# A change to a kernel

A Trainium2 kernel in raw Bass for eight cores. Each change is traced through the code before it is run; then its result is given, and at the end why.

## The inputs

From the reference program:

~~~python
D_MODEL = 1024
BATCH = 4
SEQ = 4096
DEPTH = 1
CHUNK = 64
N_META = 16
Q_BLOCK = 128
D_CONV = 512
CONV_WIDTH = 31
N_HEADS = 8
QK_NOPE = 64
QK_ROPE = 32
V_HEAD = 64
D_ATTN = N_HEADS * V_HEAD
Q_LORA = 384
KV_LORA = 256
ROPE_THETA = 10000.0
D_MIX = D_CONV + D_ATTN
D_IN = 2 * D_CONV + Q_LORA + KV_LORA + QK_ROPE
D_FF = 2816
FFN_CONV_WIDTH = 3
EPS = 1e-6
NEG = -1e30
def setup_inputs(seed: int = 0) -> dict:
    key = jax.random.key(seed)
    ks = jax.random.split(key, 24)
    f32 = jnp.float32
    def nrm(k, shape, scale):
        return jax.random.normal(k, shape, f32) * scale
    def gain(k, shape):
        return 1.0 + 0.02 * jax.random.normal(k, shape, f32)
    L = DEPTH
    return {
        'x': jax.random.normal(ks[0], (BATCH, SEQ, D_MODEL), f32),
        'meta_tokens': nrm(ks[1], (N_META, D_MODEL), 1.0),
        'mix_norm_g': gain(ks[2], (L, D_MODEL)),
        'w_in': nrm(ks[3], (L, D_MODEL, D_IN), D_MODEL ** -0.5),
        'q_norm_g': gain(ks[4], (L, Q_LORA)),
        'w_uq': nrm(ks[5], (L, Q_LORA, N_HEADS * (QK_NOPE + QK_ROPE)), Q_LORA ** -0.5),
        'kv_norm_g': gain(ks[6], (L, KV_LORA)),
        'w_ukv': nrm(ks[7], (L, KV_LORA, N_HEADS * (QK_NOPE + V_HEAD)), KV_LORA ** -0.5),
        'conv_w': nrm(ks[8], (L, CONV_WIDTH, D_CONV), CONV_WIDTH ** -0.5),
        'conv_b': nrm(ks[9], (L, D_CONV), 0.02),
        'conv_ln_g': gain(ks[10], (L, D_CONV)),
        'conv_ln_b': nrm(ks[11], (L, D_CONV), 0.02),
        'conv_out_g': gain(ks[12], (L, D_CONV)),
        'attn_out_g': gain(ks[13], (L, D_ATTN)),
        'w_out': nrm(ks[14], (L, D_MIX, D_MODEL), D_MIX ** -0.5),
        'ffn_norm_g': gain(ks[15], (L, D_MODEL)),
        'w_ffn_up': nrm(ks[16], (L, D_MODEL, 2 * D_FF), D_MODEL ** -0.5),
        'ffn_conv_w': nrm(ks[17], (L, FFN_CONV_WIDTH, 2 * D_FF), FFN_CONV_WIDTH ** -0.5),
        'ffn_conv_b': nrm(ks[18], (L, 2 * D_FF), 0.02),
        'w_ffn_down': nrm(ks[19], (L, D_FF, D_MODEL), D_FF ** -0.5),
        'final_norm_g': gain(ks[20], (D_MODEL,)),
    }
~~~

## The kernel

This version passes the check below. Parts that the changes do not touch are left out, as marked.

~~~python
import numpy as np
import ml_dtypes
from contextlib import ExitStack
import concourse.bass as bass
import concourse.mybir as mybir
from concourse.bass_utils import run_bass_kernel_spmd
F32 = mybir.dt.float32
BF = mybir.dt.bfloat16
AF = mybir.ActivationFunctionType
ALU = mybir.AluOpType
D = 1024
SEG = 512
SEGW = SEG + 2
NQ = 4 * SEGW
HALO = 32
NOWN = 2048
NPRE = 2048
NMETA = 16
NK = NPRE + NMETA + NOWN
KOWN = NPRE + NMETA
EPS = 1e-6
SCALE = 96 ** -0.5
NEGM = -30000.0
V_GOUT = 0
V_CB = 8
V_LG = V_CB + 16
V_LB = V_LG + 16
V_FW = V_LB + 16
V_FB = V_FW + 132
NV = V_FB + 44
class Arena:
    def __init__(self, nc, lo=16512, hi=229344):
        self.nc = nc
        self.lo = lo
        self.hi = hi
        self.n = 0
    def _size(self, shape, dt):
        n = 1
        for x in shape[1:]:
            n *= x
        b = n * (2 if dt == BF else 4)
        return (b + 31) // 32 * 32
    def up(self, name, shape, dt=F32):
        sz = self._size(shape, dt)
        off = self.lo
        self.lo += sz
        assert self.lo <= self.hi, ("SBUF overflow", name, self.lo, self.hi)
        self.n += 1
        return self.nc.alloc_sbuf_tensor_at("%s_%d" % (name, self.n), list(shape), dt, offset=off)
    def down(self, name, shape, dt=F32):
        sz = self._size(shape, dt)
        self.hi -= sz
        assert self.lo <= self.hi, ("SBUF overflow", name, self.lo, self.hi)
        self.n += 1
        return self.nc.alloc_sbuf_tensor_at("%s_%d" % (name, self.n), list(shape), dt, offset=self.hi)
def blocks_of(n, bs=128):
    return [(r, min(bs, n - r)) for r in range(0, n, bs)]
def build():
    nc = bass.Bass("TRN2", target_bir_lowering=False)
    es = ExitStack()
    def dram(name, shape, dt=F32, out=False):
        return nc.dram_tensor(name, list(shape), dt, kind="ExternalOutput" if out else "ExternalInput")
# ... lines 63 to 70 left out
    maskq_d = dram("maskq", [17, NQ], BF)
    ident_d = dram("ident", [128, 128], BF)
    cpat_d = dram("cpat", [128, 164], BF)
    wtab_d = dram("wtab", [128, 16, 36])
# ... lines 75 to 88 left out
    h1_d = nc.dram_tensor("h1_spill", [NOWN, D], F32, kind="Internal")
    A = Arena(nc)
    ident = A.up("ident", [128, 128], BF)
    cpat = A.up("cpat", [128, 164], BF)
    identf = A.up("identf", [128, 128])
# ... lines 94 to 97 left out
    stat1 = A.up("stat1", [128, 34 * 3])
    statu = A.up("statu", [128, 50 * 3])
    statc = A.up("statc", [128, 3, 34])
    statf = A.up("statf", [128, 18 * 3])
# ... lines 102 to 109 left out
    ps = es.enter_context(nc.psum_tensor("ps", [128, 8, 512], F32))
    psb = ps.bitcast(BF)
    mark_persist = A.lo
    ckvnT = A.up("ckvnT", [128, 2, NK], BF)
    mark_krot = A.lo
    krotT = A.up("krotT", [32, NK], BF)
    A.lo = mark_krot
    ropeq = A.up("ropeq", [128, 4, SEGW])
# ... lines 118 to 124 left out
    R = A.up("R", [128, 16, 4, 136], BF)
    def rg(g):
        return g % 4 * 4 + g // 4
    mark_R = A.lo
    T = A.up("T", [128, 16, 36, 32], BF)
# ... lines 130 to 141 left out
    junk = A.up("junk", [128, D], BF)
    junku = A.up("junku", [128, 384], BF)
    nbs = [A.up("nb%d" % i, [128, D], BF) for i in range(2)]
    nTs = [A.up("nT%d" % i, [128, 8, 512], BF) for i in range(3)]
    latkv = [A.up("latkv%d" % i, [128, 256], BF) for i in range(2)]
    latq = [A.up("latq%d" % i, [128, 384], BF) for i in range(2)]
    krot_sb = [A.up("krotsb%d" % i, [128, 32], BF) for i in range(2)]
    rtmp = A.up("rtmp", [128, 4, 16])
    sig_sb = [A.up("sig%d" % i, [128, 512]) for i in range(2)]
# ... lines 151 to 155 left out
    NX = len(xts)
# ... lines 157 to 212 left out
    def sem(name):
        return es.enter_context(nc.semaphore(name))
    def other_block(n):
        return (xp_d, n * 128, 128, "other", n, n * 128, None, n, None)
    def own_block(n):
        return (xw_d, n * 128, 128, "own", n, KOWN + n * 128, n * 128, 17 + n, 1 + n)
# ... lines 219 to 236 left out
    def units_of(b):
        return [n for n in (kv_at.get(b), q_at.get(b)) if n is not None]
    at_block = {(blk[3], blk[4]): b for b, blk in enumerate(B1)}
    NT_SLOT = [0, 1, 2, 1]
    GL = []
# ... lines 242 to 248 left out
    GLU_OF_SEG = [4, 8, 12, 20]
    GLU_OF_HALO = 16
    NWGLU = [4, 6, 7, 9, 10, 12, 13, 15]
    def nT_of(b):
        _, _, nb, kind, n = B1[b][:5]
        if kind == "own":
            return nTs[NT_SLOT[n // 4]][:, :, n % 4 * 128:n % 4 * 128 + nb]
        if kind == "halo":
            return nTs[0][:, :, 0:nb]
        return nTp[n % 2][:, :, 0:nb]
    def nT_readers(b):
        _, _, _, kind, n = B1[b][:5]
        if kind == "other" and n >= 2:
            return units_of(at_block["other", n - 2])[-1] + 1, 0
        if kind == "halo":
            return units_of(at_block["own", 3])[-1] + 1, 4
        if (kind, n) == ("own", 12):
            return units_of(at_block["own", 7])[-1] + 1, 8
        return 0, 0
    def on_dve(b):
        return b < 14 and b % 2 == 1
    def n_dve(b):
        return sum(on_dve(x) for x in range(b))
    def n_act(b):
        return b - n_dve(b)
# ... lines 274 to 297 left out
    s_nTb = sem("nT_copied_dve")
    s_plat = sem("lat_product")
    s_usq = sem("lat_squared")
    s_ume = sem("lat_mean_eps")
    s_urc = sem("lat_rstd")
    s_rope = sem("krot_parts")
    s_lat = sem("lat_normed")
    s_pltr = sem("lat_transposed")
    s_latT = sem("latT_copied")
    s_pglu = sem("glu_product")
    s_sig = sem("glu_sigmoid")
    s_glu = sem("glu_done")
    END1 = [(s_nT, n_act(NB1)), (s_nTb, n_dve(NB1)), (s_latT, NU1), (s_lat, NU1), (s_glu, 20), (s_pltr, NU1), (s_pglu, 20), (s_nb, NB1)]
    CU = [(s, v) for s in range(3) for v in range(4)] + [(3, -1)] + [(3, v) for v in range(4)]
    STAT_AFTER = {5: 0, 9: 1, 12: 2}
    TURN_AFTER = {7: 0, 11: 1, 14: 2}
    s_ysp = sem("conv_squared_pool")
    def on_pool(x):
        return CU[x][1] in (1, 3)
    def squares(x, pool):
        return sum(on_pool(y) == pool for y in range(x + 1))
    def slot_free(s, v):
        return (4 * s + v - 6) // 4 + 1
# ... lines 321 to 342 left out
    def last_conv_unit(s):
        return max(x for x, cu in enumerate(CU) if cu[0] == s)
    def tok_cols(tile, halo, kc, k, r):
        return halo[:, kc, :] if k < 0 else tile[:, kc, k * SEG + r:k * SEG + r + 128]
# ... lines 347 to 354 left out
    def key_unit(pr, c0, eng):
        return ("K", pr, c0, NMETA if c0 == NPRE else SEG, eng)
    def value_unit(pr, i):
        return ("V", pr, v_sets[i], NMETA if i == 4 else 128, "dve")
    def query_unit(h, k):
        return ("Q", h, k, 8 if k < 0 else SEG, "dve")
# ... lines 361 to 384 left out
    def evictions(un):
        return 1 if un[0] in ("V", "S", "N") or (un[0] == "Q" and un[2] < 0) else 2 if un[0] == "K" else 3
# ... lines 387 to 399 left out
    def slot_units(h, k):
        return [x for x in attention_units(h) if x[2] == k]
    def slot_supply(pr, h, k, eng):
        return [key_unit(pr, k * SEG, eng), query_unit(h, k), key_unit(pr, KOWN + k * SEG, eng), value_unit(pr, k), value_unit(pr, 5 + k)]
# ... lines 404 to 457 left out
    NG, NE = len(gidx), len(eidx)
    bank7_before = {u: bank7[i - 1] for i, u in enumerate(bank7) if i >= 1}
    def needed(un):
        _, h, k, grp, first, last = un
        tiles = {(m[0] // SEG * SEG if m[0] < NPRE else NPRE if m[0] == NPRE else KOWN + (m[0] - KOWN) // SEG * SEG) for m in grp}
        us = [supply_of[("K", h // 2, c0)] for c0 in tiles] + [supply_of[("Q", h, k)]]
        return (max([act_at[x] for x in us if x in act_at], default=0), max([kv_at3[x] for x in us if x in kv_at3], default=0),
                max(q_at3[x] for x in us if x in q_at3))
    def needed_values(un):
        return max(kv_at3[supply_of[("V", un[1] // 2, m[2] if un[0] == "H" else m[3])]] for m in un[3])
# ... lines 468 to 482 left out
    NSP = [5, 6, 5]
    NPROD = len(nprod_at)
    DOWN_BANK = [4, 0, 2, 6]
    def up_bank(m):
        return 2 * ((m + 1) % 3)
    UPU = [(j, k) for j in range(22) for k in range(4)]
# ... lines 489 to 524 left out
    def sp_phases(e, s, n0, count):
        if n0 == 0:
            e.wait_ge(s_glu, GLU_OF_SEG[s])
        for n in range(n0, n0 + count):
            f, gm = n // 4, n % 4
            e.dma_start(R[f * 32:f * 32 + 32, 4 * gm:4 * gm + 4, s, 8:136], uT[gm * 32:gm * 32 + 32, :, s, f, :]).then_inc(s_rel[s], 16)
    def sp_program(e):
        e.dma_start(xts[0][:], xp_d.ap()[0:128, :]).then_inc(s_x[0], 16)
        e.dma_start(gin[:], gin_d.ap()).then_inc(s_gin, 16)
        e.dma_start(ident[:], ident_d.ap()).then_inc(s_ident, 16)
        for b, (src, row, nb, kind, n, kcol, wcol, ck, cq) in enumerate(B1):
            if b >= NX:
                e.wait_ge(s_nb, b - NX + 1)
            if b >= 1:
                e.dma_start(xts[b % NX][:nb], src.ap()[row:row + nb, :]).then_inc(s_x[b % NX], 16)
            if b == 2:
                e.dma_start(gkv[:], gkv_d.ap()).then_inc(s_gains, 16)
# ... lines 542 to 562 left out
        for i in range(4):
            e.dma_start(KTs[i][64:96, :], krotT[:, :]).then_inc(s_msk, 16)
            for (r0, r1) in ((0, 16), (16, 17)):
                e.dma_start(KTs[i][96 + r0:96 + r1, :], maskk_d.ap()[r0:r1, :]).then_inc(s_msk, 16)
# ... lines 567 to 627 left out
    def pool_root(e, s):
        e.wait_ge(s_var, s + 1 if s < 3 else 5)
        if s == 3:
            e.tensor_tensor(lnh[:, 8:12], lnh[:, 4:8], mhalf[0:4, 0:1].broadcast_to([4, 4]), ALU.pow).then_inc(s_lrh, 1)
            e.wait_ge(s_lrh, 1)
        e.tensor_tensor(lns[:, 8:12], lns[:, 4:8], mhalf[:, 0:1].broadcast_to([128, 4]), ALU.pow).then_inc(s_lrs, 1)
        e.wait_ge(s_lrs, s + 1)
    def pool_program(e):
# ... lines 636 to 639 left out
        for t in range(STEPS1):
            b = t - 6
            if 0 <= b < NB1:
                nb = B1[b][2]
                for n in units_of(b):
                    e.wait_ge(s_usq, n + 1)
                    e.tensor_scalar(statu[:nb, 3 * n + 1:3 * n + 2], statu[:nb, 3 * n:3 * n + 1], EPS, None, ALU.add).then_inc(s_ume, 1)
                    e.wait_ge(s_ume, n + 1)
                    e.tensor_tensor(statu[:nb, 3 * n + 2:3 * n + 3], statu[:nb, 3 * n + 1:3 * n + 2], mhalf[:nb, 0:1], ALU.pow).then_inc(s_urc, 1)
            b = t - 1
            if 0 <= b < NB1:
# ... lines 651 to 686 left out
        for u in sorted(list(q_at3) + [s_at[s] - 10.5 for s in s_at] + [s_at[3] + 2.5, min(gidx) + 0.25]):
# ... lines 688 to 711 left out
            QT = QTs[h % 4]
# ... lines 713 to 733 left out
            e.wait_ge(s, v)
        for t in range(NF1 + 4):
            n = t
            if n < NF1:
                nb = F1B[n][2]
                e.wait_ge(s_oms, n + 1)
                e.tensor_tensor(statc[:nb, 2, 17 + n:18 + n], statc[:nb, 1, 17 + n:18 + n], mhalf[:nb, 0:1], ALU.pow).then_inc(s_orstd, 1)
            n = t - 3
            if 0 <= n < NF1:
                nb = F1B[n][2]
                e.wait_ge(s_hms, n + 1)
                e.tensor_tensor(statf[:nb, 3 * n + 2:3 * n + 3], statf[:nb, 3 * n + 1:3 * n + 2], mhalf[:nb, 0:1], ALU.pow).then_inc(s_hrc, 1)
        for m in range(88):
            j, k = UPU[m]
            if k == 0:
                if j == 0:
                    e.wait_ge(s_pmix, 2 * NF1)
                    for i in range(3):
                        e.wait_ge(s_spill[i], 64 * NSP[i])
                    e.wait_ge(s_pn2, NF1)
                    e.wait_ge(s_hsq, NF1)
                e.dma_start(wdn[:, j, :], wdn_d.ap()[:, j, :], max_dma_last_dim=8192).then_inc(s_wdn, 16)
            e.wait_ge(s_sg, m + 1)
            e.wait_ge(s_tap, 4 * m + 4)
            e.tensor_tensor(actT[:, j, k, 0:SEG - 2], sgs[m % 2][:, 0:SEG - 2], accs[m % 3][1][:, 2:SEG], ALU.mult).then_inc(s_act, 1)
            if k == 3 and j + 4 < 22:
                e.wait_ge(s_pux, j + 1)
                e.dma_start(wups[j % 4][:], wup_d.ap()[j + 4], max_dma_last_dim=8192).then_inc(s_wup[j % 4], 16)
        for n in range(16):
            e.wait_ge(s_dms, n + 1)
            e.tensor_tensor(statd[:, 3 * n + 2:3 * n + 3], statd[:, 3 * n + 1:3 * n + 2], mhalf[:, 0:1], ALU.pow).then_inc(s_drc, 1)
    def pe_stage1(e):
        e.wait_ge(s_ident, 16)
        glu_at = {gl[5]: m for m, gl in enumerate(GL)}
        for t in range(STEPS1):
            b = t - 7
            if 0 <= b < NB1:
                nb = B1[b][2]
                for n in units_of(b):
                    _, kind, k = U1[n]
                    tb = 2 + n % 2
                    e.wait_ge(s_lat, n + 1)
                    if n >= 2:
                        e.wait_ge(s_latT, n - 1)
                    if kind == "kv":
                        e.transpose(psb[:, tb, 0:nb], latkv[k % 2][:nb, 0:128], ident[:nb, :nb])
                        e.transpose(psb[:, tb, 128:128 + nb], latkv[k % 2][:nb, 128:256], ident[:nb, :nb])
                        e.transpose(psb[0:32, tb, 256:256 + nb], krot_sb[k % 2][:nb, 0:32], ident[:nb, :nb]).then_inc(s_pltr, 1)
                    else:
                        e.transpose(psb[:, tb, 0:nb], latq[k % 2][:nb, 0:128], ident[:nb, :nb])
                        e.transpose(psb[:, tb, 128:128 + nb], latq[k % 2][:nb, 128:256], ident[:nb, :nb])
                        e.transpose(psb[:, tb, 256:256 + nb], latq[k % 2][:nb, 256:384], ident[:nb, :nb]).then_inc(s_pltr, 1)
            if t in glu_at:
                m = glu_at[t]
                nT, last, i, k, ntok, _ = GL[m]
                e.wait_ge(s_nT, n_act(last + 1))
                e.wait_ge(s_nTb, n_dve(last + 1))
                if m == 0:
                    e.wait_ge(s_wglu, 128)
                if m >= 1:
                    e.wait_ge(s_glu, m)
                for kc in range(8):
                    e.matmul(ps[:, 6, 0:ntok], win[:, kc, i * 128:(i + 1) * 128], nT[:, kc, 0:ntok], start=(kc == 0), stop=(kc == 7))
                for kc in range(8):
                    mm = e.matmul(ps[:, 7, 0:ntok], win[:, kc, 512 + i * 128:512 + (i + 1) * 128], nT[:, kc, 0:ntok], start=(kc == 0), stop=(kc == 7))
                mm.then_inc(s_pglu, 1)
                if m >= 17:
                    pe_conv_unit(e, m - 17)
            b = t - 5
            if 0 <= b < NB1:
                nb, nT = B1[b][2], nT_of(b)
                if b == 0:
                    e.wait_ge(s_wkv, 16)
                if on_dve(b):
                    e.wait_ge(s_nTb, n_dve(b + 1))
                else:
                    e.wait_ge(s_nT, n_act(b + 1))
                for n in units_of(b):
                    _, kind, k = U1[n]
                    bank = 4 + n % 2
                    if n >= 2:
                        e.wait_ge(s_lat, n - 1)
                    if kind == "q" and k == 0:
                        e.wait_ge(s_wq, 16)
                    lo, w = (1408, 288) if kind == "kv" else (1024, 384)
                    for kc in range(8):
                        mm = e.matmul(ps[:nb, bank, 0:w], nT[:, kc, :], win[:, kc, lo:lo + w], start=(kc == 0), stop=(kc == 7))
                    mm.then_inc(s_plat, 1)
            b = t - 3
            if 0 <= b < NB1:
                nb = B1[b][2]
                e.wait_ge(s_nb, b + 1)
                if b >= 2:
                    if on_dve(b - 2):
                        e.wait_ge(s_nTb, n_dve(b - 1))
                    else:
                        e.wait_ge(s_nT, n_act(b - 1))
                for kc in range(8):
                    mm = e.transpose(psb[:, b % 2, kc * 128:kc * 128 + nb], nbs[b % 2][:nb, kc * 128:(kc + 1) * 128], ident[:nb, :nb])
                mm.then_inc(s_ptr, 1)
    def pe_conv_unit(e, x):
        s, v = CU[x]
        if x == 0:
            e.wait_ge(s_nT, n_act(NB1))
            e.wait_ge(s_nTb, n_dve(NB1))
            e.wait_ge(s_relh, 16 * 16)
        if x == 2:
            e.wait_ge(s_latT, NU1)
        if x == 4:
            e.wait_ge(s_lat, NU1)
        if v == 0:
            e.wait_ge(s_rel[s], 16 * 16)
        if s == 0:
            e.wait_ge(s_T, 4 * v + 4)
        if x >= 5:
            e.wait_ge(s_y, x - 4)
        if v < 0:
            for g in range(16):
                for m in range(1, 9):
                    mm = e.matmul(ps[:, x % 5, g * 4:g * 4 + 4], T[:, g, 4 * m:4 * m + 4, :].rearrange("p a b -> p (a b)"), R[:, rg(g), :, m - 1],
                                  start=(g == 0 and m == 1), stop=(m == 8), skip_group_check=True)
        else:
            for gi in range(4):
                g = 4 * v + gi
                for m in range(9):
                    mm = e.matmul(ps[:, x % 5, gi * 128:gi * 128 + 128], T[:, g, 4 * m:4 * m + 4, :].rearrange("p a b -> p (a b)"), R[:, rg(g), s, m:m + 128],
                                  start=(gi == 0 and m == 0), stop=(m == 8), skip_group_check=True)
        mm.then_inc(s_pcv, 1)
    def pe_stats(e, s):
        x = last_conv_unit(s)
        e.wait_ge(s_ybf, x + 1)
        e.wait_ge(s_ysq, squares(x, False))
        e.wait_ge(s_ysp, squares(x, True))
        if s >= 1:
            e.wait_ge(s_wm, s)
            e.wait_ge(s_var, s)
        for (c0, full, halo) in ((0, ybf, ybh), (4, ysq, ysh)):
            for g in range(16):
                mm = e.matmul(ps[:, 6, c0:c0 + 4], full[:, (4 * s + g // 4) % 6, g % 4, :], phase_mean, start=(c0 == 0 and g == 0), stop=(g == 15), skip_group_check=True)
            if s == 3:
                for g in range(16):
                    mm = e.matmul(ps[0:4, 6, 8 + c0:12 + c0], halo[:, g, :], phase_mean, start=False, stop=(g == 15), skip_group_check=True)
        mm.then_inc(s_pstat, 1)
    def pe_turn(e, s):
        e.wait_ge(s_wm, s + 1 if s < 3 else 5)
        e.wait_ge(s_wr, s + 1)
        e.wait_ge(s_idf, 1)
        for z in range(2):
            mm = e.transpose(ps[:, 7, 132 * z:132 * z + 128], wide[:, z, :], identf[:])
            if s == 3:
                mm = e.transpose(ps[:, 7, 132 * z + 128:132 * z + 132], wideh[:, z, :], identf[0:4, 0:4])
        return mm
    def pe_stage2(e):
        for x in range(3, 17):
            pe_conv_unit(e, x)
            if x in STAT_AFTER:
                if x == 5:
                    e.wait_ge(s_cpat, 16)
                    e.wait_ge(s_plat, NU1)
                    e.wait_ge(s_glu, 20)
                pe_stats(e, STAT_AFTER[x])
# ... lines 895 to 899 left out
    def pe_attention(e):
# ... lines 901 to 903 left out
        for t in range(len(U3) + 4):
            u = t
            if u in nprod_at:
                un = U3[u]
                if u in slot:
                    r = slot[u]
                    bank = 2 * (r % 3)
                    if r >= 3:
                        v = slot_user[r - 3]
# ... lines 913 to 916 left out
                else:
                    bank = 7
                    if u not in bank7_before:
                        e.wait_ge(s_mr, 3)
# ... lines 921 to 926 left out
                if un[0] == "K":
                    _, pr, c0, n, eng = un
                    for kc in range(2):
                        mm = e.matmul(ps[:, bank, 0:n], wk[:, kc, pr * 128:(pr + 1) * 128], ckvnT[:, kc, c0:c0 + n], start=(kc == 0), stop=(kc == 1))
                    mm.then_inc(s_prod, 1)
                elif un[0] == "V":
                    _, pr, vs, nk, eng = un
                    for i, bi in enumerate(vs):
                        for kc in range(2):
                            mm = e.matmul(ps[:nk, bank, i * 128:(i + 1) * 128], ckvnT[:, kc, v_cols[bi]:v_cols[bi] + nk], wv[:, kc, pr * 128:(pr + 1) * 128],
                                          start=(i == 0 and kc == 0), stop=(kc == 1), skip_group_check=True)
                    mm.then_inc(s_prod, 1)
# ... lines 939 to 949 left out
                else:
                    _, h, k, n, eng = un
                    for kc in range(3):
                        qin = cqnH[:, kc, :] if k < 0 else cqnT[:, kc, k * SEG:(k + 1) * SEG]
                        mm = e.matmul(ps[:, bank, 0:n], wuq[:, kc, h, :], qin, start=(kc == 0), stop=(kc == 2))
                    mm.then_inc(s_prod, 1)
            elif u in gidx:
# ... lines 957 to 968 left out
                KT, QT = KTs[h % 4], QTs[h % 4]
# ... lines 970 to 1019 left out
    def pe_mix(e):
# ... lines 1021 to 1023 left out
        for t in range(NF1 + 4):
            n = t
            if n < NF1:
# ... lines 1027 to 1029 left out
                for i in range(4):
                    src = ohal[:, i * 128:(i + 1) * 128] if n == 0 else otok[:, n - 1, i * 128:(i + 1) * 128]
                    mm = e.transpose(psb[:, 7, i * 128:i * 128 + nb], src, ident[:nb, :nb])
                mm.then_inc(s_potr, 1)
            n = t - 2
# ... lines 1035 to 1048 left out
            if 0 <= n < NF1:
# ... lines 1050 to 1053 left out
                for kc in range(8):
                    mm = e.transpose(psb[:, 6, kc * 128:kc * 128 + nb], n2s[n % 2][:nb, kc * 128:(kc + 1) * 128], ident[:nb, :nb])
                mm.then_inc(s_pn2, 1)
            if t >= NF1 + 1:
                pe_up_unit(e, t - NF1 - 1)
    def pe_up(e):
        for m in range(3, 88):
            pe_up_unit(e, m)
# ... lines 1062 to 1074 left out
                    mm = e.matmul(ps[:, b0 + z, :], wups[j % 4][:, kc, z * 128:(z + 1) * 128], nT2[:, kc, k, 0:SEG], start=(kc == 0), stop=(kc == 7))
            mm.then_inc(s_pup, 1)
            if k == 3:
                for z in range(2):
                    for kc in range(8):
                        mm = e.matmul(ps[:, 6 + z, j * 16:(j + 1) * 16], wups[j % 4][:, kc, z * 128:(z + 1) * 128], nT2[:, kc, :, SEG - 2:SEG + 2],
                                      start=(j == 0 and kc == 0), stop=(kc == 7), skip_group_check=True)
                mm.then_inc(s_pux, 1)
    def pe_down(e):
        e.wait_ge(s_wdn, 16 * 22)
        for n in range(16):
            b0 = DOWN_BANK[n % 4]
            if n % 4 == 0:
                e.wait_ge(s_act, 85 + n // 4)
            if n == 3:
                e.wait_ge(s_ext, 13)
            if n < 3:
                e.wait_ge(s_tap, 4 * (86 + n))
            if n >= 4:
                e.wait_ge(s_dadd, 2 * (n - 3))
            k, r = n // 4, (n % 4) * 128
            for half in range(2):
                for j in range(22):
                    mm = e.matmul(ps[:, b0 + half, :], actT[:, j, k, r:r + 128], wdn[:, j, half * 512:(half + 1) * 512], start=(j == 0), stop=(j == 21))
                if n == 15 or half == 1:
                    mm.then_inc(s_pdn, 1)
    def pe_program(e):
        pe_stage1(e)
        pe_stage2(e)
        pe_attention(e)
        pe_mix(e)
        pe_up(e)
        pe_down(e)
    def act_stage1(e):
        glu_at = {gl[5] + 1: m for m, gl in enumerate(GL)}
        for t in range(STEPS1):
            b = t - 8
            if 0 <= b < NB1:
                nb, kcol, wcol = B1[b][2], B1[b][5], B1[b][6]
                for n in units_of(b):
                    tb = 2 + n % 2
                    e.wait_ge(s_pltr, n + 1)
                    if U1[n][1] == "kv":
                        src = psb[:, tb, 0:256].rearrange("p (k t) -> p k t", k=2)[:, :, 0:nb]
                        e.activation(ckvnT[:, :, kcol:kcol + nb], src, AF.Copy)
                        e.activation(krotT[0:32, kcol:kcol + nb], psb[0:32, tb, 256:256 + nb], AF.Copy).then_inc(s_latT, 1)
                    else:
                        if wcol == -1:
                            src = psb[:, tb, 0:384].rearrange("p (k f s n) -> p k s f n", k=3, f=4, s=4)[:, :, :, 2:4, 7]
                            e.activation(cqnH[:].rearrange("p k (s t) -> p k s t", s=4), src, AF.Copy).then_inc(s_latT, 1)
                        else:
                            src = psb[:, tb, 0:384].rearrange("p (k t) -> p k t", k=3)
                            e.activation(cqnT[:, :, wcol:wcol + nb], src, AF.Copy).then_inc(s_latT, 1)
            if t in glu_at:
                m = glu_at[t]
                ntok = GL[m][4]
                e.wait_ge(s_pglu, m + 1)
                if m >= 2:
                    e.wait_ge(s_glu, m - 1)
                e.activation(sig_sb[m % 2][:, 0:ntok], ps[:, 7, 0:ntok], AF.Sigmoid).then_inc(s_sig, 1)
            b = t - 6
            if 0 <= b < NB1:
                nb = B1[b][2]
                for n in units_of(b):
                    w = 256 if U1[n][1] == "kv" else 384
                    e.wait_ge(s_plat, n + 1)
                    if n >= 1:
                        e.wait_ge(s_usq, n)
                    e.activation(junku[:nb, 0:w], ps[:nb, 4 + n % 2, 0:w], AF.Square, scale=w ** -0.5, accum_out=statu[:nb, 3 * n + 0:3 * n + 1]).then_inc(s_usq, 1)
            b = t - 4
            if 0 <= b < NB1 and not on_dve(b):
                nb = B1[b][2]
                e.wait_ge(s_ptr, b + 1)
                lat_done, glu_done = nT_readers(b)
                if lat_done:
                    e.wait_ge(s_plat, lat_done)
                if glu_done:
                    e.wait_ge(s_pglu, glu_done)
                src = psb[:, b % 2, :].rearrange("p (k t) -> p k t", k=8)[:, :, 0:nb]
                e.activation(nT_of(b), src, AF.Copy).then_inc(s_nT, 1)
            b = t - 1
            if 0 <= b < NB1:
                nb = B1[b][2]
                e.wait_ge(s_x[b % NX], 16 * (b // NX + 1))
                if b >= 1:
                    e.wait_ge(s_xsq, b)
                e.activation(junk[:nb], xts[b % NX][:nb], AF.Square, scale=D ** -0.5, accum_out=stat1[:nb, 3 * b + 0:3 * b + 1]).then_inc(s_xsq, 1)
    def act_square_unit(e, x):
        s, v = CU[x]
        if v >= 0 and 4 * s + v >= 6:
            e.wait_ge(s_pstat, slot_free(s, v))
        e.wait_ge(s_y, x + 1)
        if v < 0:
            e.activation(ysh[:], ys[s][:, :, 128:132], AF.Square).then_inc(s_ysq, 1)
        else:
            e.activation(ysq[:, (4 * s + v) % 6, :, :], ys[s][:, 4 * v:4 * v + 4, 0:128], AF.Square).then_inc(s_ysq, 1)
    def act_swish(e, s):
        for g in range(16):
            if g % 8 == 0:
                e.wait_ge(s_t2, 2 * s + g // 8 + 1)
            e.activation(R[:, rg(g), s, 8:136], ys[s][:, g, 0:128], AF.Silu, bias=vecs[:, V_LB + g:V_LB + g + 1],
                         scale=vecs[:, V_LG + g:V_LG + g + 1]).then_inc(s_sw, 1)
        if s == 3:
            e.wait_ge(s_hz, 2)
            e.activation(swHp[:], ys[s][:, :, 128:132], AF.Silu).then_inc(s_swh, 1)
    def act_stage2(e):
        for (s, v) in END1:
            e.wait_ge(s, v)
        e.wait_ge(s_vecs, 16)
# ... lines 1184 to 1194 left out
    def act_attention(e):
        for u, un in enumerate(U3):
# ... lines 1197 to 1200 left out
            if u in act_at:
                _, pr, c0, n, eng = un
                e.wait_ge(s_prod, nprod_at[u])
                for i in range(2):
                    ev = e.activation(KTs[2 * pr % 4 + i][0:64, c0:c0 + n], ps[64 * i:64 * i + 64, 2 * (slot[u] % 3), 0:n], AF.Copy)
                ev.then_inc(s_pact, 1)
                continue
# ... lines 1208 to 1213 left out
            if kind == "H":
                if h >= 1:
                    e.wait_ge(s_pv, pv_halo[h - 1])
                e.activation(PTh[:].rearrange("p b c -> p (b c)")[:, 0:232], ps[:, b0, 0:232], AF.Exp, scale=SCALE).then_inc(s_exp, 1)
            else:
                w = grp[-1][5] + SEG - grp[-1][4]
                nk = max(m[1] for m in grp)
                if g >= 3:
                    e.wait_ge(s_pv, g - 2)
                e.activation(PTs[g % 3][:nk, 0:w], ps[:nk, b0:b0 + 2, :].rearrange("p b c -> p (b c)")[:, 0:w], AF.Exp, scale=SCALE).then_inc(s_exp, 1)
    def act_mix(e):
        for (s, v) in END3:
            e.wait_ge(s, v)
        for t in range(NF1 + 4):
            n = t
            if n < NF1:
                nb = F1B[n][2]
                src = ohal[:, :] if n == 0 else otok[:, n - 1, :]
                if n >= 1:
                    e.wait_ge(s_osq, n)
                e.activation(junko[:nb], src, AF.Square, scale=512 ** -0.5, accum_out=statc[:nb, 0, 17 + n:18 + n]).then_inc(s_osq, 1)
                e.wait_ge(s_osq, n + 1)
                e.activation(statc[:nb, 1, 17 + n:18 + n], statc[:nb, 0, 17 + n:18 + n], AF.Identity, bias=EPS).then_inc(s_oms, 1)
            n = t - 4
            if 0 <= n < NF1:
                nb = F1B[n][2]
                e.wait_ge(s_pn2, n + 1)
                src = psb[:, 6, :].rearrange("p (k t) -> p k t", k=8)
                k, r, nb = F1B[n]
                if n == 0:
                    for hh in range(2):
                        n8 = src[:, 4 * hh:4 * hh + 4, 0:8].rearrange("p h (k c) -> p h k c", c=2)
                        if hh == 0:
                            e.activation(nT2[:, 0:4, :, 0:2], n8, AF.Copy)
                        else:
                            e.activation(nT2[:, 4:8, :, 0:2], n8, AF.Copy).then_inc(s_nT2, 1)
                else:
                    for hh in range(2):
                        ev = e.activation(nT2[:, 4 * hh:4 * hh + 4, k, 2 + r:2 + r + 128].rearrange("c k (n f) -> c k f n", f=4),
                                          src[:, 4 * hh:4 * hh + 4, 0:128].rearrange("c k (f n) -> c k f n", f=4), AF.Copy)
                    ev.then_inc(s_nT2, 1)
            n = t - 2
            if 0 <= n < NF1:
                nb = F1B[n][2]
                e.wait_ge(s_h, 4 * n + 4)
                e.activation(junk5[:nb], h1s[n % 3][:nb], AF.Square, accum_out=statf[:nb, 3 * n:3 * n + 1]).then_inc(s_hsq, 1)
                e.wait_ge(s_hsq, n + 1)
                e.activation(statf[:nb, 3 * n + 1:3 * n + 2], statf[:nb, 3 * n:3 * n + 1], AF.Identity, bias=EPS, scale=1.0 / D).then_inc(s_hms, 1)
    def act_up(e):
        e.wait_ge(s_pmix, 2 * NF1)
        for t in range(88 + 3):
            m = t - 1
            if 0 <= m < 88:
# ... lines 1267 to 1270 left out
                for z in range(2):
                    cc = j + 22 * z
                    e.activation(accs[m % 3][z][:], ps[:, up_bank(m) + z, :], AF.Identity,
                                 bias=vecs[:, V_FB + cc:V_FB + cc + 1], scale=vecs[:, V_FW + cc * 3 + 2:V_FW + cc * 3 + 3]).then_inc(s_acc, 1)
            m = t - 2
            if 0 <= m < 88:
# ... lines 1277 to 1282 left out
    def act_down(e):
        for n in range(15):
            e.wait_ge(s_dadd, 2 * n + 2)
            e.activation(junk6[:], h1r[n % 3][:], AF.Square, accum_out=statd[:, 3 * n:3 * n + 1]).then_inc(s_dsq, 1)
            e.wait_ge(s_dsq, n + 1)
            e.activation(statd[:, 3 * n + 1:3 * n + 2], statd[:, 3 * n:3 * n + 1], AF.Identity, bias=EPS, scale=1.0 / D).then_inc(s_dms, 1)
        e.wait_ge(s_dadd, 31)
        e.activation(junk6[:, 0:512], h1r[0][:, 0:512], AF.Square, accum_out=statd[:, 48:49]).then_inc(s_dsq, 1)
        e.wait_ge(s_dsq, 16)
        e.activation(statd[:, 49:50], statd[:, 48:49], AF.Identity, bias=EPS, scale=1.0 / D).then_inc(s_dhalf, 1)
        e.wait_ge(s_dadd, 32)
        e.activation(junk6[:, 512:1024], h1r[0][:, 512:1024], AF.Square, accum_out=statd[:, 45:46]).then_inc(s_dsq, 1)
        e.wait_ge(s_dsq, 17)
        e.wait_ge(s_dhalf, 1)
        e.activation(statd[:, 46:47], statd[:, 45:46], AF.Identity, bias=statd[:, 49:50], scale=1.0 / D).then_inc(s_dms, 1)
    def act_program(e):
        act_stage1(e)
        act_stage2(e)
        act_attention(e)
        act_mix(e)
        act_up(e)
        act_down(e)
    def dve_stage1(e):
        e.wait_ge(s_ident, 16)
        e.tensor_copy(identf[:], ident[:]).then_inc(s_idf, 1)
        glu_at = {gl[5] + 1: m for m, gl in enumerate(GL)}
        for t in range(STEPS1):
            if t in glu_at:
                m = glu_at[t]
                _, _, i, k, ntok, _ = GL[m]
                e.wait_ge(s_sig, m + 1)
                if k < 0:
                    e.tensor_tensor(uTh[:, :, i, :, :].rearrange("c f s n -> c f (s n)"), ps[:, 6, 0:128].rearrange("c (f x) -> c f x", f=4),
                                    sig_sb[m % 2][:, 0:128].rearrange("c (f x) -> c f x", f=4), ALU.mult).then_inc(s_glu, 1)
                else:
                    e.tensor_tensor(uT[:, i, k, :, :].rearrange("c f (r n) -> c r f n", r=4),
                                    ps[:, 6, 0:512].rearrange("c (r f n) -> c r f n", r=4, f=4),
                                    sig_sb[m % 2][:, 0:512].rearrange("c (r f n) -> c r f n", r=4, f=4), ALU.mult).then_inc(s_glu, 1)
            b = t - 6
            if 0 <= b < NB1:
                nb, ck, cq = B1[b][2], B1[b][7], B1[b][8]
                for n in units_of(b):
                    _, kind, k = U1[n]
                    bank = 4 + n % 2
                    if n == 0:
                        e.wait_ge(s_gains, 16 * 2)
                    e.wait_ge(s_urc, n + 1)
                    if kind == "kv":
                        if k >= 2:
                            e.wait_ge(s_pltr, kv_order[k - 2] + 1)
                        x1 = ps[:nb, bank, 256:272]
                        x2 = ps[:nb, bank, 272:288]
                        cos = csk[:nb, ck, 0:16]
                        sin = csk[:nb, ck, 16:32]
                        kr = krot_sb[k % 2]
                        e.tensor_tensor(rtmp[:nb, 0, :], x1, cos, ALU.mult).then_inc(s_rope, 1)
                        e.tensor_tensor(rtmp[:nb, 1, :], x2, sin, ALU.mult).then_inc(s_rope, 1)
                        e.wait_ge(s_rope, 6 * k + 2)
                        e.tensor_tensor(kr[:nb, 0:16], rtmp[:nb, 0, :], rtmp[:nb, 1, :], ALU.subtract).then_inc(s_rope, 1)
                        e.tensor_tensor(rtmp[:nb, 2, :], x2, cos, ALU.mult).then_inc(s_rope, 1)
                        e.tensor_tensor(rtmp[:nb, 3, :], x1, sin, ALU.mult).then_inc(s_rope, 1)
                        e.wait_ge(s_rope, 6 * k + 5)
                        e.tensor_tensor(kr[:nb, 16:32], rtmp[:nb, 2, :], rtmp[:nb, 3, :], ALU.add).then_inc(s_rope, 1)
                        e.scalar_tensor_tensor(latkv[k % 2][:nb, 0:256], ps[:nb, bank, 0:256], statu[:nb, 3 * n + 2:3 * n + 3], gkv[:nb], ALU.mult, ALU.mult).then_inc(s_lat, 1)
                    else:
                        if k == 0:
                            e.wait_ge(s_gq, 16)
                        if k >= 2:
                            e.wait_ge(s_pltr, q_order[k - 2] + 1)
                        e.scalar_tensor_tensor(latq[k % 2][:nb, 0:384], ps[:nb, bank, 0:384], statu[:nb, 3 * n + 2:3 * n + 3], gq[:nb], ALU.mult, ALU.mult).then_inc(s_lat, 1)
            b = t - 4
            if 0 <= b < NB1 and on_dve(b):
                nb = B1[b][2]
                e.wait_ge(s_ptr, b + 1)
                src = psb[:, b % 2, :].rearrange("p (k t) -> p k t", k=8)[:, :, 0:nb]
                e.tensor_copy(nT_of(b), src).then_inc(s_nTb, 1)
            b = t - 2
            if 0 <= b < NB1:
                nb = B1[b][2]
                if b == 0:
                    e.wait_ge(s_gin, 16)
                e.wait_ge(s_xrc, b + 1)
                if b >= 2:
                    e.wait_ge(s_ptr, b - 1)
                e.scalar_tensor_tensor(nbs[b % 2][:nb], xts[b % NX][:nb], stat1[:nb, 3 * b + 2:3 * b + 3], gin[:nb], ALU.mult, ALU.mult).then_inc(s_nb, 1)
            if t == 19:
                e.wait_ge(s_wtab, 16)
                e.wait_ge(s_cpat, 16)
            if t == 36:
                e.wait_ge(s_plat, units_of(at_block["other", 16])[-1] + 1)
            if 19 <= t < 33 or t in (36, 37):
                g = t - 19 if t < 33 else t - 22
                e.tensor_tensor(T[:, g, :, :], chan_eye.unsqueeze(1).broadcast_to([128, 36, 32]),
                                wtab[:, g, :].unsqueeze(2).broadcast_to([128, 36, 32]), ALU.mult).then_inc(s_T, 1)
    def dve_variance(e, s):
        e.wait_ge(s_pstat, s + 1)
        if s >= 1:
            e.wait_ge(s_pex, s)
            e.wait_ge(s_lrs, s)
        if s == 3:
            e.tensor_copy(wideh[:, 0, :].rearrange("p (f c) -> p f c", c=32), ps[0:4, 6, 8:12].unsqueeze(2).broadcast_to([4, 4, 32])).then_inc(s_wm, 1)
            e.wait_ge(s_wm, 4)
            e.tensor_tensor(lnh[:, 0:4], ps[0:4, 6, 8:12], wideh[:, 0, 0:128:32], ALU.mult).then_inc(s_v1, 1)
            e.wait_ge(s_v1, 4)
            e.scalar_tensor_tensor(lnh[:, 4:8], ps[0:4, 6, 12:16], EPS, lnh[:, 0:4], ALU.add, ALU.subtract).then_inc(s_var, 1)
        e.tensor_copy(wide[:, 0, :].rearrange("p (f c) -> p f c", c=32), ps[:, 6, 0:4].unsqueeze(2).broadcast_to([128, 4, 32])).then_inc(s_wm, 1)
        e.wait_ge(s_wm, s + 1 if s < 3 else 5)
        e.tensor_tensor(lns[:, 0:4], ps[:, 6, 0:4], wide[:, 0, 0:128:32], ALU.mult).then_inc(s_v1, 1)
        e.wait_ge(s_v1, s + 1 if s < 3 else 5)
        e.scalar_tensor_tensor(lns[:, 4:8], ps[:, 6, 4:8], EPS, lns[:, 0:4], ALU.add, ALU.subtract).then_inc(s_var, 1)
    def dve_widen(e, s):
        e.wait_ge(s_lrs, s + 1)
        if s == 3:
            e.wait_ge(s_lrh, 1)
            e.tensor_copy(wideh[:, 1, :].rearrange("p (f c) -> p f c", c=32), lnh[:, 8:12].unsqueeze(2).broadcast_to([4, 4, 32]))
        e.tensor_copy(wide[:, 1, :].rearrange("p (f c) -> p f c", c=32), lns[:, 8:12].unsqueeze(2).broadcast_to([128, 4, 32])).then_inc(s_wr, 1)
    def dve_turned(e, s):
        w = 132 if s == 3 else 128
        if s >= 1:
            e.wait_ge(s_t1, 2 * s)
            e.wait_ge(s_t2, 2 * s)
        return e.tensor_copy(mr[:, :, 0:w], ps[:, 7, 0:264].rearrange("p (z n) -> p z n", z=2)[:, :, 0:w])
    def dve_centre(e, s):
        w = 132 if s == 3 else 128
        if s < 3:
            e.wait_ge(s_mr, s + 1)
        e.wait_ge(s_ysq, squares(last_conv_unit(s), False))
        e.wait_ge(s_ysp, squares(last_conv_unit(s), True))
        e.wait_ge(s_ybf, last_conv_unit(s) + 1)
        for hf in range(2):
            y = ys[s][:, 8 * hf:8 * hf + 8, 0:w]
            e.tensor_tensor(y, y, mr[:, 0, 0:w].unsqueeze(1).broadcast_to([128, 8, w]), ALU.subtract).then_inc(s_t1, 1)
    def dve_scale(e, s, hf):
        w = 132 if s == 3 else 128
        if hf == 0:
            e.wait_ge(s_t1, 2 * s + 2)
        y = ys[s][:, 8 * hf:8 * hf + 8, 0:w]
        e.tensor_tensor(y, y, mr[:, 1, 0:w].unsqueeze(1).broadcast_to([128, 8, w]), ALU.mult).then_inc(s_t2, 1)
    def dve_halo_gain(e):
        yh = ys[3][:, :, 128:132]
        e.wait_ge(s_t2, 8)
        e.tensor_tensor(yh, yh, vecs[:, V_LG:V_LG + 16].unsqueeze(2).broadcast_to([128, 16, 4]), ALU.mult).then_inc(s_hz, 1)
        e.wait_ge(s_hz, 1)
        e.tensor_tensor(yh, yh, vecs[:, V_LB:V_LB + 16].unsqueeze(2).broadcast_to([128, 16, 4]), ALU.add).then_inc(s_hz, 1)
# ... lines 1427 to 1454 left out
    def dve_attention(e):
# ... lines 1456 to 1459 left out
        for t in range(len(U3) + 5):
# ... lines 1461 to 1472 left out
            if u in eidx:
                _, h, k = U3[u]
                n = eidx[u]
                bank = 6
                if n == 0:
                    e.wait_ge(s_pstat, 4)
# ... lines 1479 to 1483 left out
                if k < 0:
                    e.reciprocal(rd[0:8, 0:1], ps[0:8, bank, 64:65]).then_inc(s_orc, 1)
                    e.wait_ge(s_orc, n + 1)
                    e.tensor_scalar(ohal[:, h * 64:(h + 1) * 64], ps[0:8, bank, 0:64], rd[0:8, 0:1], None, ALU.mult).then_inc(s_omul, 1)
                else:
                    pv = ps[:, bank, 0:260].rearrange("p (q d) -> p q d", q=4)
                    e.reciprocal(rd[:, :], pv[:, :, 64]).then_inc(s_orc, 1)
                    e.wait_ge(s_orc, n + 1)
                    e.tensor_tensor(otok[:, 4 * k:4 * k + 4, h * 64:(h + 1) * 64], pv[:, :, 0:64], rd[:, :].unsqueeze(2).broadcast_to([128, 4, 64]), ALU.mult).then_inc(s_omul, 1)
            u = t - 1
            if u in kv_at3 or u in q_at3:
# ... lines 1495 to 1518 left out
                else:
# ... lines 1520 to 1522 left out
                    QT = QTs[h % 4]
# ... lines 1524 to 1535 left out
    def dve_mix(e):
# ... lines 1537 to 1540 left out
        for t in range(NF1 + 4):
            n = t
            if n < NF1:
                nb = F1B[n][2]
                e.wait_ge(s_potr, n + 1)
                if n >= 3:
                    e.wait_ge(s_pmix, 2 * (n - 2))
                e.tensor_copy(oTs[n % 3][:, :, 0:nb], psb[:, 7, 0:512].rearrange("p (i t) -> p i t", i=4)[:, :, 0:nb]).then_inc(s_oT, 1)
            n = t - 2
            if 0 <= n < NF1:
# ... lines 1551 to 1570 left out
    def dve_up(e):
        for t in range(88 + 3):
            m = t - 1
            if 0 <= m < 88:
                j, k = UPU[m]
                for z in range(2):
                    cc = j + 22 * z
                    ac = accs[m % 3][z][:, 2:SEG]
                    bank = up_bank(m) + z
                    e.wait_ge(s_acc, 2 * m + z + 1)
                    e.scalar_tensor_tensor(ac, ps[:, bank, 1:SEG - 1], vecs[:, V_FW + cc * 3 + 1:V_FW + cc * 3 + 2], ac, ALU.mult, ALU.add).then_inc(s_tap, 1)
                    e.wait_ge(s_tap, 4 * m + 2 * z + 1)
                    e.scalar_tensor_tensor(ac, ps[:, bank, 0:SEG - 2], vecs[:, V_FW + cc * 3:V_FW + cc * 3 + 1], ac, ALU.mult, ALU.add).then_inc(s_tap, 1)
        e.wait_ge(s_pux, 22)
        for z in range(2):
# ... lines 1586 to 1623 left out
    def dve_program(e):
        dve_stage1(e)
        dve_stage2(e)
        dve_attention(e)
        dve_mix(e)
        dve_up(e)
        dve_down(e)
# ... lines 1631 to 1638 left out
def _rows(v, n):
    return np.ascontiguousarray(np.asarray(v, np.float32).reshape(n, 128).T)
ORDER = np.arange(512).reshape(4, 32, 4).transpose(0, 2, 1).reshape(512)
HORDER = np.arange(32).reshape(8, 4).T
def _prep_shared(inp):
    f = lambda a: np.asarray(a, np.float32)
    sh = {}
    sh["meta"] = np.ascontiguousarray(f(inp["meta_tokens"]))
    sh["ident"] = np.eye(128, dtype=np.float32).astype(ml_dtypes.bfloat16)
    vecs = np.zeros((128, NV), np.float32)
    gout = np.concatenate([f(inp["conv_out_g"])[0], f(inp["attn_out_g"])[0]])
    vecs[:, V_GOUT:V_GOUT + 8] = _rows(gout, 8)
    phased = lambda v: np.tile(np.asarray(v, np.float32).reshape(16, 32).T, (4, 1))
# ... lines 1652 to 1664 left out
    cpat[:, 0:32] = np.tile(np.eye(32), (4, 1))
# ... lines 1666 to 1692 left out
    lk = np.tile(ORDER, 4) // 64
# ... lines 1694 to 1700 left out
def _cs_table(pos, nblk_rows):
    inv = 1.0 / (10000.0 ** (np.arange(0, 32, 2, dtype=np.float32) / np.float32(32)))
    inv = inv.astype(np.float32)
    out = np.zeros((128, len(pos), 32), np.float32)
    for b, p in enumerate(pos):
        ang = (np.asarray(p, np.float32)[:, None] * inv[None, :]).astype(np.float32)
        out[:len(p), b, 0:16] = np.cos(ang)
        out[:len(p), b, 16:32] = np.sin(ang)
    return out
# ... lines 1710 to 1743 left out
def core_slice(exp, c):
    b, p = c // 2, c % 2
    return np.concatenate([exp[b, (2 * k + p) * 512:(2 * k + p + 1) * 512] for k in range(4)], axis=0)
_NC_CACHE = {}
# ... lines 1748 to 1766 left out
~~~

## The check

Each version is built for the chip and then run in the instruction-level simulator with its race detector on. The run must end, and the outputs must be finite and agree with the reference within bounds. A version can fail by a data race, a semaphore race, a deadlock, NaN or inf, wrong values, a read of memory that it has not written, or a refusal by the build. The simulator fills memory that was never written with NaN and refuses most reads of bytes that still belong to an earlier tile. The race detector takes semaphore waits and drains, with what follows from them, as order. Queue order serves between TensorE's matmuls and transposes, except in the row-tile case below; on another engine it does not order a compute instruction's write after an earlier compute instruction's read, whatever the distance. It also counts as data races, when nothing orders them, two engines on one PSUM bank and 32-partition quadrant, reads included; two matmuls from different row tiles of one tiling mode into one bank and quadrant; and two Pool instructions in which different Q7 cores both read or both write the same 16 partitions, the cores being counted from each operand's start partition. A wait on an engine's compute instruction covers its earlier compute instructions. Most reads of SBUF or PSUM bytes last written under another tensor's name are refused, padding included.

## Change 1, to the kernel above

~~~diff
--- before.py
+++ after.py
@@ -1326,7 +1326,7 @@
                     bank = 4 + n % 2
                     if n == 0:
                         e.wait_ge(s_gains, 16 * 2)
-                    e.wait_ge(s_urc, n + 1)
+                    e.wait_ge(s_usq, n + 1)
                     if kind == "kv":
                         if k >= 2:
                             e.wait_ge(s_pltr, kv_order[k - 2] + 1)
@@ -1343,12 +1343,14 @@
                         e.tensor_tensor(rtmp[:nb, 3, :], x1, sin, ALU.mult).then_inc(s_rope, 1)
                         e.wait_ge(s_rope, 6 * k + 5)
                         e.tensor_tensor(kr[:nb, 16:32], rtmp[:nb, 2, :], rtmp[:nb, 3, :], ALU.add).then_inc(s_rope, 1)
+                        e.wait_ge(s_urc, n + 1)
                         e.scalar_tensor_tensor(latkv[k % 2][:nb, 0:256], ps[:nb, bank, 0:256], statu[:nb, 3 * n + 2:3 * n + 3], gkv[:nb], ALU.mult, ALU.mult).then_inc(s_lat, 1)
                     else:
                         if k == 0:
                             e.wait_ge(s_gq, 16)
                         if k >= 2:
                             e.wait_ge(s_pltr, q_order[k - 2] + 1)
+                        e.wait_ge(s_urc, n + 1)
                         e.scalar_tensor_tensor(latq[k % 2][:nb, 0:384], ps[:nb, bank, 0:384], statu[:nb, 3 * n + 2:3 * n + 3], gq[:nb], ALU.mult, ALU.mult).then_inc(s_lat, 1)
             b = t - 4
             if 0 <= b < NB1 and on_dve(b):
~~~

### Trace

1. Hunks, in order.
 - Hunk 1, `dve_stage1`, branch `b = t - 6`: the wait before the kv/q split changes from `s_urc` at `n + 1` to `s_usq` at `n + 1`. It governs the rope reads of PSUM bank `4 + n % 2`, columns 256 to 287, and the writes of `rtmp` and `krot_sb[k % 2]`.
 - Hunk 2, kv branch: `s_urc` at `n + 1` is added just before the `latkv` product, which reads `statu` column `3n + 2`.
 - Hunk 2, q branch: the same wait is added before the `latq` product, after `s_gq` and `s_pltr`.
 No buffer, shape, operand or increment changes.

2. Does `s_usq` order the rope reads after the matmuls that fill the bank? PE ends unit n with `mm.then_inc(s_plat, 1)`. ACT does `e.wait_ge(s_plat, n + 1)`, then the Square with `.then_inc(s_usq, 1)`. Unit 0: `s_plat` 1, Square, `s_usq` 1, DVE passes. Unit 25 needs 26. `statu` has 50 triples, so the last index is 49 and its wait is 50. The kv matmul writes `w = 288` columns, so 256 to 287 are written. Closed by ACT's `s_plat` wait.

3. Can DVE and ACT now meet in one PSUM bank? ACT's Square reads columns 0 to 255 of the same bank and quadrants, and the Trainium skill's PSUM page says that reads against reads collide, too. The Square of unit n itself increments `s_usq`, and the Trainium skill states that an engine-attached update fires on completion. At unit 0 the Square on bank 4 is over before the first rope read. ACT may then be on unit 1, which is bank 5. Its next use of bank 4 is unit 2, needing `s_plat` 3.
 PE writes unit 2 only after `e.wait_ge(s_lat, n - 1)`, which is `s_lat` 1, given by DVE's last read of unit 0. At unit 25, bank 5, the next user is unit 27, and PE waits for `s_lat` 26. Units 48 and 49 have no successor in the loop. The banks stay apart.

4. Is `statu` column `3n + 2` still ready when DVE uses it as a pointer scalar? Pool waits for `s_usq` at n + 1, adds EPS with `s_ume`, waits for that, then does pow with `.then_inc(s_urc, 1)`. In the kv branch the new wait stands directly before the `scalar_tensor_tensor`. In the q branch it stands there as well. Unit 0 needs `s_urc` 1, unit 25 needs 26, unit 49 needs 50. The rope instructions name no `statu` column. Both readers are closed by their own wait.

5. Do the six rope instructions overrun a previous user of `rtmp`? Queue order does not cover a write after an earlier read on DVE. For kv index k, rows 0 and 1 are rewritten at its start. The subtraction of k - 1 was increment `6(k-1) + 3`, and DVE passed `6(k-1) + 5` in that unit, so it had finished. Rows 2 and 3 are rewritten after `s_rope` reaches `6k + 2`, which includes the addition of k - 1 at `6k`. With k = 1, the waits seen are 5, then 8; with k = 32, they are 191 (k = 31), then 194. None of this leaned on `s_urc`.

6. `krot_sb[k % 2]` has PE as reader. The wait `s_pltr` at `kv_order[k - 2] + 1` precedes the rope and is kept. That transpose is the unit's last one, so the same wait covers the `latkv` slot. PE reads the new `krot` only after `s_lat` at n + 1, and that increment comes from the later product on DVE; a wait on it covers the earlier addition.

7. Does the rope need anything that only `s_urc` brought, such as `csk`? The `s_gains` wait at 32 stays ahead of unit 0. The load of `csk` is in left-out lines of `sp_program` or Pool's opening, so its semaphore is not visible. The printed 32 counts two loads, and only `gkv` is printed. The two tables that the kv path reads are `gkv` and `csk`, which fits that count, although the second load remains unseen. No printed line makes `s_urc` carry a table load.

8. Could there be a deadlock or a semaphore race? Pool's unit n waits for `s_usq`, already what DVE waits for; nothing printed in Pool's unit chain waits for the rope. ACT's Square of unit n waits for `s_plat` n + 1 and `s_usq` n. DVE still reaches `s_urc` in the same unit as before, so no edge to an earlier DVE instruction is new. `s_usq` has one incrementing engine, each increment chained by ACT's wait at n, and no printed line clears it. Values only grow, so an early ACT cannot falsify DVE's wait.

9. The later instructions of the iteration (`nT` copy, `nbs` product, `T` build) still follow a passed `s_urc`, since either branch contains it. Operand starts and dtypes are unchanged, so no new hardware rule arises.

10. Weighing: no fault was found. The riskiest new access is the early rope read of bank `4 + n % 2` close behind ACT's Square; it is closed by `e.wait_ge(s_usq, n + 1)`, with PE held off by `s_lat`. The unseen `csk` load leaves a small remainder. The forecast is that the version passes.

Verdict before the run: it passes the check (chance of passing: 96 in 100).

### Result

The version passed the check. It also gave the right result on a Trainium2 chip.

## Why change 1 passed

A near version failed with a data race:

~~~text
PsumBankConflict: PSUM bank conflict (core 0): DVE READ(ps) and the earlier Activation READ(ps) both use PSUM bank 3, partitions 0-31, and nothing orders them: the earlier instruction is Activation instruction #7 and engine DVE is only synchronized with Activation instructions through #5.
Prior Instruction I-12684 : ACT Activation out=[dt.bfloat16@junku_38_80_set:[[384, 128], [1, 256]], dt.float32@statu_6_48_set:[[150, 128], [1, 1]]] in=[dt.float32@ps_set+1536:[[4096, 128], [1, 256]], 0, 0.0625, 0] func=ActivationFunctionType.Square  update:S[lat_squared]++1
[cut]
~~~

From that version to this one (the hunks that bear on the fault; 5 others are left out):

~~~diff
--- before.py
+++ after.py
@@ -1324,8 +1324,8 @@
                 for n in units_of(b):
                     _, kind, k = U1[n]
-                    bank = 3 + n % 3
+                    bank = 4 + n % 2
                     if n == 0:
                         e.wait_ge(s_gains, 16 * 2)
-                    e.wait_ge(s_plat, n + 1)
+                    e.wait_ge(s_usq, n + 1)
                     if kind == "kv":
                         if k >= 2:
~~~

The easiest place to break is the first rope read of bank `4 + n % 2`, now issued without waiting for Pool's `s_urc`. ACT's Square reads columns of the same bank and quadrants just before. The task's check counts two engines on one bank and quadrant as a race, reads included, and the PSUM page gives the same hazard on silicon.

Moved earlier, the DVE chain now waits with `e.wait_ge(s_usq, n + 1)`, which the old wait on `s_urc` implied through Pool. That increment sits on the Square of unit n itself, which also waited for `s_plat`. The wait therefore orders both the matmul and the Square before the rope. PE's `e.wait_ge(s_lat, n - 1)` keeps the bank from being refilled until DVE's product is done, and each product has its own `s_urc` wait for the `statu` scalar.

The near version waited on `s_plat` instead, so the matmul was covered but the Square was not. Its message names an ACT Square of width 256 reading `ps_set+1536`, bank 3, into the first `statu` column. That is unit 0, whose sum goes to `statu` column 0 and whose bank was `3 + n % 3`. The DVE read is likely unit 0's first rope product: the message names only `READ(ps)`. DVE was synchronized with ACT through #5, and the Square is #7. The bank numbering did not cause it; same-unit reads share a bank under either formula.

The trace in hindsight. The forecast was right. Step 3 decided it: the Square of unit n carries the `s_usq` increment, so ACT has left the bank before DVE reads it; step 2 adds the matmul through `s_plat`. The recounts hold: 33 kv and 17 q units make 50, PE's unit 27 waits for `s_lat` 26, and the rope waits that guard the rewrites of `rtmp` are 5 (passed at k = 0) then 8 for k = 1, and 191 (passed at k = 31) then 194 for k = 32. Step 7 rested on left-out lines for the `csk` load; the pass settles, for the simulated run, that no unordered or unwritten `csk` read was found. The separate chip run gave the right result.

To carry over. When a PSUM read is moved ahead of a wait on a later stage, check that the replacement wait covers the last other engine's access to that bank and quadrant, reads included, and not only the matmul that filled it.
